# A change to a kernel

A Trainium2 kernel in raw Bass. Each change is traced through the code before it is run; then its result is given, and at the end why.

## The inputs

From the reference program:

~~~python
D_MODEL = 1024
BATCH = 1
SEQ = 512
DEPTH = 2
N_MIXERS = 2
EXPAND = 2
D_INNER = EXPAND * D_MODEL
EPS = 1e-6
GLA_HEADS = 4
GLA_KEY_DIM = D_MODEL // 2
GLA_DK = GLA_KEY_DIM // GLA_HEADS
GLA_DV = D_INNER // GLA_HEADS
GLA_GATE_RANK = 16
GLA_GATE_TAU = 16.0
GLA_CHUNK = 64
GLA_IN = 2 * GLA_KEY_DIM + 2 * D_INNER + GLA_GATE_RANK
S5_GROUP = 16
S5_GROUPS = D_INNER // S5_GROUP
S5_STATE = 64
S5_DT_MIN = 1e-3
S5_DT_MAX = 1e-1
S5_IN = 2 * D_INNER
N_GLA = (DEPTH + 1) // 2
N_S5 = DEPTH // 2
DEPTH_2 = 1
N_META = 16
ROPE_THETA = 10000.0
BLOCK_Q = 128
MLA_HEADS = 8
MLA_Q_RANK = 256
MLA_KV_RANK = 128
MLA_NOPE_DIM = 64
MLA_ROPE_DIM = 32
MLA_QK_DIM = MLA_NOPE_DIM + MLA_ROPE_DIM
MLA_V_DIM = 64
DSA_HEADS = 8
DSA_HEAD_DIM = 64
IDX_HEADS = 8
IDX_DIM = 64
TOPK_MAX = 256
MIX_WIDTH = MLA_HEADS * MLA_V_DIM + DSA_HEADS * DSA_HEAD_DIM
C_IN = sum(IN_SIZES)
D_FF_RAW = -(-8 * D_MODEL // 3)
D_FF = -(-D_FF_RAW // 256) * 256
_drawn_inputs = setup_inputs
def setup_inputs(seed=0):
    out = dict(first_inputs(seed))
    for name, value in second_inputs(seed + 1).items():
        if name != "x":
            out[name + "_2"] = value
    return out
def setup_inputs(seed=0):
    import zlib
    import numpy as np
    out = dict(_drawn_inputs(seed))
    spreads = {}
    factors = {'gla_norm': 3.199,
     'gla_head_gain': 5.782,
     's5_norm': 8.0,
     's5_lam_re': 8.0,
     's5_log_dt': 2.708,
     's5_b_re': 3.427,
     's5_b_im': 3.424,
     's5_c_re': 3.442,
     's5_c_im': 3.415,
     's5_b_glu': 8.0,
     'final_norm': 3.691,
     'attn_norm_g_2': 3.568,
     'mla_q_norm_g_2': 8.0,
     'mla_kv_norm_g_2': 8.0,
     'ffn_norm_g_2': 3.735,
     'final_norm_g_2': 2.783}
    for name, (base, spread) in spreads.items():
        noise = np.random.default_rng([zlib.crc32(name.encode()), seed]).standard_normal(out[name].shape)
        drawn = base * np.exp(spread * noise) if base else spread * noise
        out[name] = __import__('jax').numpy.asarray(drawn.astype(out[name].dtype))
    for name, factor in factors.items():
        out[name] = (out[name] * factor).astype(out[name].dtype)
    return out
~~~

## The kernel

This version passes the check below. Parts that the changes do not touch are left out, as marked.

~~~python
import math
from contextlib import ExitStack
import numpy as np
import concourse.bass as bass
from concourse import mybir
F32 = mybir.dt.float32
I32 = mybir.dt.int32
U32 = mybir.dt.uint32
F32R = mybir.dt.float32r
ALU = mybir.AluOpType
ACT = mybir.ActivationFunctionType
AX_X = mybir.AxisListType.X
P = 128
T = 512
D = 1024
KD = D // P
EPS = 1e-6
GH, GDK, GDV, GCH, GRANK, GTAU = 4, 128, 512, 64, 16, 16.0
DI = 2 * D
KI = DI // P
G_Q, G_K, G_V, G_Z, G_R = 0, 512, 1024, 3072, 5120
NPAIR = T // P
NCH = T // GCH
SG, SGRP, SP_ = 128, 16, 64
TB = 8
NB = T // TB
NB1 = NB + 1
# ... lines 28 to 36 stand in the diff
TPAD = 640
MH, MQR, MKR, MNOPE, MROPE, MV = 8, 256, 128, 64, 32, 64
MQK = MNOPE + MROPE
DH, DHD = 8, 64
TOPK = 128
# ... lines 42 to 53 left out
PV_GLA, PV_BG, PV_HG, PV_S5, PV_BGLU, PV_DS, PV_FIN, PV_ATT, PV_GQ, PV_GKV, PV_FFN, PV_FIN2, PV_N = \
# ... lines 55 to 93 left out
        self.t, self.loads, self.slot = t, loads, t % 2
class Plan:
    def __init__(self):
        self.loads, self.tiles, self.last_use, self.value = [], {}, [], []
        self.n, self.count = 0, [0] * NSLOT
        self.size = []
    def load(self, *parts):
        n = len(self.loads)
        self.size.append(max(at + int(np.prod(shape)) for _, at, shape, *_ in parts))
        self.loads.append(parts)
        self.count[n % NSLOT] += 16 * len(parts)
        self.value.append(self.count[n % NSLOT])
        self.last_use.append(None)
        return n
# ... lines 108 to 114 left out
def build(nc, a, out):
    w1 = a["gla_w_in"][0].rearrange("(k p) m -> p k m", p=P)
    wo1 = a["gla_w_out"][0].rearrange("(k p) m -> p k m", p=P)
    w2 = a["s5_w_in"][0].rearrange("(k p) m -> p k m", p=P)
    wg2 = a["s5_w_glu"][0].rearrange("(k p) m -> p k m", p=P)
# ... lines 120 to 127 left out
    plan = Plan()
    def pairs(stage, w, c0, n):
        for m in range(0, n, 2):
            ld = plan.load((w[:, :, c0 + m * P:c0 + (m + 2) * P], 0, (KD, 2 * P)))
            plan.tile(stage, ld)
            plan.tile(stage, ld)
    def singles(stage, w, n):
        for m in range(n):
            plan.tile(stage, plan.load((w[:, :, m * P:(m + 1) * P], 0, (KI, P))))
    def token_major(stage, w, c0, n, tiles):
        for m in range(n):
            lds = [plan.load((w[:, 4 * j:4 * j + 4, c0 + m * T:c0 + (m + 1) * T], 0, (4, T))) for j in range(2)]
            for _ in range(tiles):
                plan.tile(stage, *lds)
    pairs("gla_q", w1, G_Q, 4)
    pairs("gla_k", w1, G_K, 4)
    plan.tile("gla_r", plan.load((w1[:, :, G_R + GRANK - P:G_R + GRANK], 0, (KD, P))))
    token_major("gla_v", w1, G_V, 4, 2)
    pairs("gla_z", w1, G_Z, KI)
    singles("gla_out", wo1, KD)
# ... lines 148 to 167 stand in the diff
    plan.tile("ckv", ld)
    plan.tile("kr", ld)
    pairs("qs", w3, A_QS, 4)
    pairs("ks", w3, A_KS, 4)
    pairs("qi", w3, A_QI, 4)
    ld = plan.load((w3[:, :, A_KI:A_WI], 0, (KD, P), slice(0, 64)), (w3[:, :, A_KI:A_WI], 0, (KD, P), slice(64, P)),
                   (w3[:, :, A_WI:A_END], KD * P, (KD, 8)))
    plan.tile("ki", ld)
    plan.tile("wi", ld)
    token_major("vs", w3, A_VS, 1, 3)
    ld = plan.load((wuq, 0, (2, MH * MQK)))
    for _ in range(MH):
        plan.tile("uq", ld)
    ld = plan.load((wukv, 0, (MH * P,)))
    for _ in range(MH):
        plan.tile("ukn", ld)
    for _ in range(3):
        plan.tile("ukvv", ld)
    pairs("attn_out", wo3, 0, KD)
    for m in range(KF):
        ld = plan.load((wga[:, :, m * P:(m + 1) * P], 0, (KD, P)), (wup[:, :, m * P:(m + 1) * P], KD * P, (KD, P)))
        plan.tile("ffn_up", ld)
    for m in range(KD):
        plan.tile("ffn_down", *[plan.load((wdn[:, 11 * j:11 * j + 11, m * P:(m + 1) * P], 0, (11, P))) for j in range(2)])
    tiles = plan.tiles
# ... lines 193 to 199 left out
    SPLITS, VALS, split_at, val_at = {}, {}, 0, 0
    for name, k, counted in (("gla", KD, 1), ("gla2", KD, 1), ("o", KI, 1), ("s5", KD, 1), ("g", KI, 0), ("z", KI, 1),
                             ("attn", KD, 1), ("cq", 2, 1), ("ckv", 1, 1), ("oa", KD, 0), ("ffn", KD, 1), ("h", KF, 0)):
        SPLITS[name] = (split_at, k)
# ... lines 204 to 213 left out
    with ExitStack() as ctx:
# ... lines 215 to 219 left out
        def place(name, shape, at=None, dt=F32):
            size = int(np.prod(shape[1:])) * 4
            off = (top[0] if at is None else at) + 31 & -32
            t = nc.alloc_sbuf_tensor_at(name, list(shape), dt, offset=off)
            if at is None:
                top[0] = off + size
            ends.append(off + size)
            return t, off + size
# ... lines 228 to 231 left out
        ring_lo, _ = place("ring_lo", [P, NSLOT, SLOT], ring_off, F32R)
# ... lines 233 to 235 left out
        pv = keep("pv", [P, PV_N])
        pvr_off = top[0] + 31 & -32
        pvr = keep("pvr", [P, 2 * P])
        sq = keep("sq", [P, 2, T2])
        rsc = keep("rsc", [P, 8])
        rs1 = keep("rs1", [P, T])
# ... lines 242 to 245 left out
        XT = keep("XT", [P, KD, T])
        lo = top[0] + 31 & -32
        K1 = 1024
        HTh, _ = place("HTh", [P, KD, T], lo, F32R)
        HTl, _ = place("HTl", [P, KD, T], lo + 16 * K1, F32R)
        QG, _ = place("QG", [P, GH, T], lo + 32 * K1)
        KG, _ = place("KG", [P, GH, T], lo + 40 * K1)
        LA, _ = place("LA", [P, GH, T], lo + 48 * K1)
        ATT = LA
        KE, _ = place("KE", [P, NPAIR, GH * GDK], lo + 56 * K1)
        V, _ = place("V", [P, NPAIR, DI], lo + 64 * K1)
        xtok, _ = place("xtok", [P, NPAIR, D], lo + 64 * K1)
# ... lines 258 to 265 left out
        S, _ = place("S", [P, 3, GH * GDV], lo)
        O, _ = place("O", [P, KI, T], lo + 96 * K1)
        Ol, _ = place("Ol", [P, KI, T], lo + 96 * K1, F32R)
        Oh, _ = place("Oh", [P, KI, T], lo + 64 * K1, F32R)
        HT2h, _ = place("HT2h", [P, KD, T], lo + 32 * K1, F32R)
        HT2l, _ = place("HT2l", [P, KD, T], lo + 48 * K1, F32R)
        SZ, _ = place("SZ", [P, 2, T], lo)
        gmask, o = place("gmask", [P, T], lo + 128 * K1)
        dec, _ = place("dec", [P, GH, NCH], o)
# ... lines 275 to 284 left out
        r8f8, _ = place("r8f8", [P, 2, P], pvr_off)
# ... lines 286 to 294 left out
        U, _ = place("U", [P, KI, T], lo + 64 * K1)
        HT5h, _ = place("HT5h", [P, KD, T], lo + 96 * K1, F32R)
        HT5l, _ = place("HT5l", [P, KD, T], lo + 112 * K1, F32R)
        def factor_at(name, off):
            return place(name, [P, BG, TB * SGRP], off)[0]
        KM = [factor_at(f"KM{p_}", xt_off + 4 * K1 * p_) for p_ in range(2)]
        W1 = [factor_at("W10", lo), factor_at("W11", lo + 4 * K1), factor_at("W12", xt_off + 8 * K1)]
        M, o = place("M", [P, BG, NB1], xt_off + 12 * K1)
        assert o <= lo
        Bn = [factor_at(f"Bn{p_}", lo + (8 + 4 * p_) * K1) for p_ in range(2)]
        w_tmp = factor_at("w_tmp", lo + 16 * K1)
        WB = factor_at("WB", lo + 20 * K1)
        b_tmp = factor_at("b_tmp", lo + 26 * K1)
        M_tmp, _ = place("M_tmp", [P, BG, NB1], lo + 128 * K1)
        YB, YIN = sq[:, 0, 0:T], sq[:, 1, 0:T]
        SZ5 = [rs1[:, 0:T], ssq[:, 0:T]]
# ... lines 311 to 317 stand in the diff
        U2h, o = place("U2h", [P, KD, TPAD], o, F32R)
        U2l, att_lo = place("U2l", [P, KD, TPAD], o, F32R)
        o = u2_lo
        Km, o = place("Km", [P, MH, T2], o)
        Qm, o = place("Qm", [P, MH, T], o)
        PB, o = place("PB", [P, 3, TPAD], o)
        assert o <= att_lo
        OAh, _ = place("OAh", [P, KD, T], u2_lo, F32R)
        o = att_lo
        Vm, o = place("Vm", [P, 5, MH * MV], o)
        MT, _ = place("MT", [P, D], att_lo)
# ... lines 329 to 342 left out
        OAl, _ = place("OAl", [P, KD, T], oa_lo, F32R)
# ... lines 344 to 346 left out
        CK, _ = place("CK", [P, T2], o)
# ... lines 348 to 353 left out
        U3h, _ = place("U3h", [P, KD, T], xt_off, F32R)
        U3l, o = place("U3l", [P, KD, T], u2_lo, F32R)
        HF, _ = place("HF", [P, KF, T], o)
# ... lines 357 to 361 left out
        PS = ctx.enter_context(nc.psum_tensor("PS", [P, 4, 512], F32))
        PA = ctx.enter_context(nc.psum_tensor("PA", [P, 4, 512], F32))
        def sem(name):
            return ctx.enter_context(nc.semaphore(name))
        landed = [sem(f"landed{i}") for i in range(NSLOT)]
        tile_done = sem("tile_done")
        slot_free = [sem("slot_free0"), sem("slot_free1")]
        con_in, pv_in, x_in, wg_in, out_done = sem("con_in"), sem("pv_in"), sem("x_in"), sem("wg_in"), sem("out_done")
        pv_ps, pv_sb = sem("pv_ps"), sem("pv_sb")
        rs_ps = sem("rs_ps")
        squares_summed, half_used = sem("squares_summed"), sem("half_used")
        whi_ready, wlo_ready = sem("whi_ready"), sem("wlo_ready")
        val_ready, xhi_ready, xlo_ready = sem("val_ready"), sem("xhi_ready"), sem("xlo_ready")
        xT_ps, xT_sb = sem("xT_ps"), sem("xT_sb")
        sq_ready, sq_used, std_ready, rstd_ready, normed = (
            sem("sq_ready"), sem("sq_used"), sem("std_ready"), sem("rstd_ready"), sem("normed"))
        act_chain, dve_chain, pool_chain = sem("act_chain"), sem("dve_chain"), sem("pool_chain")
        wg_zero, gate_ps, gate_ev, gl_ready, la_ready, ex_ready, de_ready, kx_ready, qkg_ready, ke_ready = (
            sem("wg_zero"), sem("gate_ps"), sem("gate_ev"), sem("gl_ready"), sem("la_ready"), sem("ex_ready"),
            sem("de_ready"), sem("kx_ready"), sem("qkg_ready"), sem("ke_ready"))
        keT_ps, keT_sb, att_ps, att_sb, kv_ps, S_ready, o_ps, o_sb = (
            sem("keT_ps"), sem("keT_sb"), sem("att_ps"), sem("att_sb"), sem("kv_ps"), sem("S_ready"), sem("o_ps"), sem("o_sb"))
        par_in, gx_ready, tp_ready, pt_ps, pt_sb, pw_ready, sin_ready = (
            sem("par_in"), sem("gx_ready"), sem("tp_ready"), sem("pt_ps"), sem("pt_sb"), sem("pw_ready"), sem("sin_ready"))
        u_out = [sem(f"u_out{i}") for i in range(4)]
# ... lines 387 to 392 stand in the diff
            sem("km_ready"), sem("v_ps"), sem("m_ready"), sem("y_ps"), sem("y_sb"))
        frac_ready, rot_ready, dk_ready, rot_used, yd_ready, gelu_done = (
            sem("frac_ready"), sem("rot_ready"), sem("dk_ready"), sem("rot_used"), sem("yd_ready"), sem("gelu_done"))
        ident = con[:, C_ID:C_ID + P]
        ones = con[:, C_ONE:C_ONE + P]
        def read_out(eng, tile):
            eng.wait_ge(slot_free[tile.slot], tile.t // 2 + 1)
        mt_in, mt_ps, mt_sb, rt_in, pad_zero = sem("mt_in"), sem("mt_ps"), sem("mt_sb"), sem("rt_in"), sem("pad_zero")
        ro_ps, ro_read, roped, kr_copied, pb_zero = sem("ro_ps"), sem("ro_read"), sem("roped"), sem("kr_copied"), sem("pb_zero")
        score_ps, score_free, relu_ready, acc_used, max_ready, exp_ready, rsum_ready, p_ready = (
            sem("score_ps"), [sem("score_free0"), sem("score_free1")], sem("relu_ready"), sem("acc_used"), sem("max_ready"),
            sem("exp_ready"), sem("rsum_ready"), sem("p_ready"))
        pT_ps, pT_sb, pv_out_ps, oa_ready = sem("pT_ps"), sem("pT_sb"), sem("pv_out_ps"), sem("oa_ready")
        silu_ready, ot_ps, ot_sb = sem("silu_ready"), sem("ot_ps"), sem("ot_sb")
# ... lines 407 to 411 left out
        def split(ap, i):
# ... lines 413 to 433 left out
        def selection_rounds(kind, i, h):
            if kind == "mla":
                return i, 2 if i == 0 or h < 2 else 1
            return i + 1, {4: 1, 5: 1, 6: 2, 7: 2}.get(h, 0) if i + 1 < NPAIR else 0
        for i in range(NPAIR):
# ... lines 439 to 444 stand in the diff
        TWO_PI = 6.283185
        def by_block(ap):
            return ap.rearrange("p (n s) -> p s n", s=TB)
        def sn(ap):
# ... lines 449 to 453 left out
        def parts_view(n, shape, at=0):
            return slot_view(n, shape, at, ring_hi), slot_view(n, shape, at, ring_lo)
        def both(pair, *index):
            return tuple(x[index] for x in pair)
        WIDE = [name for name in NORMS if NORMS[name][2] >= 4]
        def summed(name, i):
            return sum(NORMS[other][2] - 2 for other in WIDE[:WIDE.index(name)]) + max(i, 1)
# ... lines 461 to 465 left out
        def scale_rows(width):
            return PA[:, 0:2, :].rearrange("p a b -> p (a b)")[:, 0:width]
        def low_parts(eng, n):
            if n in DVE_LOADS:
# ... lines 470 to 477 stand in the diff
                eng.wait_ge(xlo_ready, sum(SPLITS[name]))
            else:
                eng.wait_ge(normed, PLAIN[name] + NORMS[name][2])
        KV_ORDER = [(c, h) for tt in range(NPAIR) for h in range(GH) for c in (2 * tt, 2 * tt + 1) if c < NCH - 1]
        KV_COUNT = {ch: n + 1 for n, ch in enumerate(KV_ORDER)}
        def halves(ap, width):
            return ap.rearrange("p (h n) -> p h n", h=2)
        def pe_program(pe):
            def weights_in(n):
                low_parts(pe, n)
            def open_tile(tile):
                weights_in(tile.loads[0])
                if tile.t >= 2:
                    pe.wait_ge(slot_free[tile.slot], tile.t // 2)
# ... lines 492 to 495 left out
            def feature_tile(tile, weights, rhs, nk, width=T, rows=P, split=None):
                open_tile(tile)
                for k in range(nk):
                    if split:
                        pe.wait_ge(xlo_ready, SPLITS[split][0] + k + 1)
                    w, x = weights(k), rhs(k)
                    if width == T:
                        m = product(PS[0:rows, 2 * tile.slot, 0:T], w, x, k == 0, k == nk - 1)
                    else:
                        for h in range(2):
                            m = product(PS[0:rows, 2 * tile.slot + h, 0:HALF], w, tuple(y[:, h * HALF:(h + 1) * HALF] for y in x),
                                        k == 0, k == nk - 1)
                m.then_inc(tile_done, 1)
            def pair_stage(stage, rhs, width=T, split=None, then=None):
                first = tiles[stage][:2] if split else []
                for tile in first:
                    open_tile(tile)
                for k in range(KD if split else 0):
                    pe.wait_ge(xlo_ready, SPLITS[split][0] + k + 1)
                    for i, tile in enumerate(first):
# ... lines 516 to 518 left out
                        if k == KD - 1:
                            m.then_inc(tile_done, 1)
# ... lines 521 to 527 left out
            def single_stage(stage, rhs, split=None):
                for i, tile in enumerate(tiles[stage]):
                    w = parts_view(tile.loads[0], (KI, P))
                    feature_tile(tile, lambda k: both(w, slice(None), k), rhs, KI, split=split if i == 0 else None)
# ... lines 532 to 534 left out
            def token_stage(stage, x, ntiles):
                for i, tile in enumerate(tiles[stage]):
                    first = 2 * (i % ((ntiles + 1) // 2))
# ... lines 538 to 577 left out
            pe.transpose(PS[:, 0, 0:PV_N], pvr[0:PV_N, 0:P], con[0:PV_N, C_ID:C_ID + PV_N]).then_inc(pv_ps, 1)
# ... lines 579 to 638 left out
                            m = pe.matmul(dst[:, r], S[:, (c - 1) % 3, es], QG[:, h, c * GCH:(c + 1) * GCH],
                                          start=False, stop=c == 2 * tt + 1)
                    m.then_inc(o_ps, 1)
                    no += 1
            pair_stage("gla_z", lambda k: both((HT2h, HT2l), slice(None), k), split="gla2",
# ... lines 644 to 656 stand in the diff
                pe.wait_ge(small_in[b % 2], 16 * 7 * (b // 2 + 1))
                if b > 0:
                    pe.wait_ge(cz_sb, b)
                pe.transpose(PS[:, 3, 0:P], CN[:, b % 2, 0:P], ident)
                pe.transpose(PS[:, 3, P:2 * P], CN[:, b % 2, SP_:SP_ + P], ident).then_inc(c_ps, 1)
            def b_to_rows(b, h):
# ... lines 663 to 665 left out
                for g in range(4):
                    ins = pe.transpose(PS[:, 1, g * P:(g + 1) * P], Bn[b % 2][:, 4 * h + g, :], ident)
# ... lines 668 to 694 left out
            first = tiles["s5_u"][:S5_FIRST]
            open_tile(first[0])
            open_tile(first[1])
            w = parts_view(first[0].loads[0], (KD, 2 * P))
            for k in range(KD):
                pe.wait_ge(xlo_ready, SPLITS["s5"][0] + k + 1)
                for i in range(2):
                    ins = product(PS[:, 2 * first[i].slot, 0:T], both(w, slice(None), k, slice(i * P, (i + 1) * P)),
                                  both((HT5h, HT5l), slice(None), k), k == 0, k == KD - 1)
                    if k == KD - 1:
# ... lines 705 to 728 stand in the diff
                if len(beside) > 1:
                    dense(*beside[1], 0, 3)
                if b + 1 < NBATCH:
                    inside(b + 1)
                if len(beside) > 1:
                    dense(*beside[1], 3, 6)
# ... lines 735 to 743 stand in the diff
            for k in range(KD):
                m = pe.transpose(PA[:, 2, k * NM:(k + 1) * NM], MT[0:NM, k * P:(k + 1) * P], con[0:NM, C_ID:C_ID + NM])
            m.then_inc(mt_ps, 1)
            norm("attn", T2)
            U2 = (U2h, U2l)
            def queries(k):
                return both(U2, slice(None), k, slice(NM, T2))
            def keyed(k):
                return both(U2, slice(None), k, slice(0, T2))
            pair_stage("cq", queries, split="attn")
            w = parts_view(tiles["ckv"][0].loads[0], (KD, A_QS - A_CKV))
# ... lines 755 to 786 left out
            m.then_inc(tile_done, 1)
# ... lines 788 to 791 left out
            pe.wait_ge(xlo_ready, sum(SPLITS["cq"]))
# ... lines 793 to 797 left out
            pe.wait_ge(xlo_ready, sum(SPLITS["ckv"]))
# ... lines 799 to 803 left out
            for i, tile in enumerate(tiles["ukvv"]):
# ... lines 805 to 808 left out
                m.then_inc(tile_done, 1)
# ... lines 810 to 823 left out
            def with_values(m):
                kind, i, h = ATT_UNITS[m]
# ... lines 826 to 889 left out
        def act_program(act):
            chain = [0]
            def link(ins):
                chain[0] += 1
                ins.then_inc(act_chain, 1)
                act.wait_ge(act_chain, chain[0])
# ... lines 896 to 928 left out
            def split_weights(upto):
                while done[0] <= min(upto, len(plan.loads) - 1):
                    n = done[0]
                    done[0] += 1
                    act.wait_ge(landed[n % NSLOT], plan.value[n])
                    act.activation(ring_hi[:, n % NSLOT, 0:plan.size[n]], ring[:, n % NSLOT, 0:plan.size[n]], ACT.Copy)\
                        .then_inc(whi_ready, 1)
            def high(name, i, src, dst):
                if name in VALS:
                    act.wait_ge(val_ready, VALS[name] + i + 1)
                act.activation(dst, src, ACT.Copy).then_inc(xhi_ready, 1)
# ... lines 940 to 985 left out
            def value(i):
                tile = tiles["gla_v"][i]
                split_weights(tile.loads[-1] + 1)
                act.wait_ge(tile_done, tile.t + 1)
                tt = (i % 2) * 2
                act.activation(V[:, tt:tt + 2, (i // 2) * T:(i // 2 + 1) * T], PS[:, 2 * tile.slot:2 * tile.slot + 2, :], ACT.Copy)\
                    .then_inc(slot_free[tile.slot], 1)
# ... lines 993 to 995 left out
            for h in range(GH):
# ... lines 997 to 1003 left out
                act.activation(la_e[:], la_e[:], ACT.Ln, bias=con[:, C_ONE:C_ONE + 1]).then_inc(gl_ready, 1)
# ... lines 1005 to 1026 left out
            for tt in range(NPAIR):
                for h in range(GH):
                    act.wait_ge(o_ps, n + 1)
                    act.activation(O[:, 4 * h:4 * h + 4, tt * P:(tt + 1) * P],
                                   PA[:, 2 + n % 2, :].rearrange("p (e c) -> p e c", e=4), ACT.Copy).then_inc(o_sb, 1)
# ... lines 1032 to 1035 left out
            for i, tile in enumerate(tiles["gla_z"]):
# ... lines 1037 to 1040 left out
                if i >= 2:
                    act.wait_ge(val_ready, VALS["o"] + i - 1)
                act.wait_ge(tile_done, tile.t + 1)
                act.activation(SZ[:, i % 2, :], PS[:, 2 * tile.slot, :], ACT.Silu).then_inc(slot_free[tile.slot], 1)
                if i > 0:
                    high("o", i - 1, O[:, i - 1, :], Oh[:, i - 1, :])
            high("o", KI - 1, O[:, KI - 1, :], Oh[:, KI - 1, :])
            output_squares("gla_out", "s5", lambda k: XT[:, k, :])
            for i in range(KD):
                high("s5", i, sq[:, i % 2, 0:T], HT5h[:, i, :])
            def u_tile(m):
                tile = tiles["s5_u"][m]
                act.wait_ge(tile_done, tile.t + 1)
                act.activation(U[:, m, :], PS[:, 2 * tile.slot, :], ACT.Copy).then_inc(slot_free[tile.slot], 1)
                read_out(act, tile)
# ... lines 1056 to 1071 stand in the diff
                    act.wait_ge(w_ready, b - 1)
                act.activation(CZ[:, b % 2, :], PS[:, 3, 0:2 * P], ACT.Copy).then_inc(cz_sb, 1)
            def rotations_of(b):
                act.wait_ge(frac_ready, b + 1)
                act.activation(rot_s[:], rot_c[:], ACT.Sin, scale=sg2pi[:, 0:1]).then_inc(rot_ready, 1)
                act.wait_ge(rot_ready, 2 * b + 1)
                link(act.activation(rot_c[:], rot_c[:], ACT.Abs))
                act.activation(rot_c[:], rot_c[:], ACT.Sin, scale=-TWO_PI, bias=con[:, C_HPI:C_HPI + 1]).then_inc(rot_ready, 1)
                if b > 0:
                    act.wait_ge(m_ready, b)
                act.activation(dk[:, :, 1:NB1], r8f8[:, 0, b * BG:(b + 1) * BG].unsqueeze(2).broadcast_to([P, BG, NB]), ACT.Copy)\
                    .then_inc(dk_ready, 1)
            def b_rows(b, h):
# ... lines 1085 to 1087 left out
                act.activation(WB[:, 4 * h:4 * h + 4, :], PS[:, 1, :].rearrange("p (g m) -> p g m", g=4), ACT.Copy).then_inc(wb_sb, 1)
# ... lines 1089 to 1098 left out
            def outputs_of(b):
# ... lines 1100 to 1102 left out
                act.activation(YB, PA[:, 0, :], ACT.Copy).then_inc(y_sb, 1)
# ... lines 1104 to 1107 left out
            def gelu(b):
                act.wait_ge(yd_ready, b + 1)
                act.activation(U[:, b, :], U[:, b, :], ACT.Gelu_apprx_tanh).then_inc(gelu_done, 1)
            split_weights(S5_LOAD + 2)
            u_tile(0)
            u_tile(1)
            columns(0)
            columns(1)
            u_tile(2)
            b_rows(0, 0)
            b_rows(0, 1)
            u_tile(3)
            rotations_of(0)
            masked(0)
# ... lines 1122 to 1162 stand in the diff
            output_squares("s5_out", "fin", lambda k: XT[:, k, :])
            act.wait_ge(mt_ps, 1)
            act.activation(X2[:, :, 0:NM], PA[:, 2, 0:KD * NM].rearrange("p (k m) -> p k m", k=KD), ACT.Copy).then_inc(mt_sb, 1)
            act.wait_ge(mt_sb, 1)
            for i in range(KD):
# ... lines 1168 to 1171 left out
            def wide(tile, dst, rows=slice(0, P)):
                split_weights(tile.loads[-1] + 1)
                act.wait_ge(tile_done, tile.t + 1)
                act.activation(dst.rearrange("p (h n) -> p h n", h=2), PS[rows, 2 * tile.slot:2 * tile.slot + 2, 0:HALF], ACT.Copy)\
                    .then_inc(slot_free[tile.slot], 1)
# ... lines 1177 to 1196 left out
            act.wait_ge(tile_done, tile.t + 1)
            act.activation(WI[:], PS[:, 2 * tile.slot, 0:NPAIR * 8].rearrange("p (i h) -> p i h", i=NPAIR), ACT.Copy, scale=8 ** -0.5)\
                .then_inc(slot_free[tile.slot], 1)
            def values(stage, dst):
                for i, tile in enumerate(tiles[stage]):
                    split_weights(tile.loads[-1] + 1)
                    act.wait_ge(tile_done, tile.t + 1)
                    nb = 2 if i < 2 else 1
                    act.activation(dst[:, 2 * i:2 * i + nb, :], PS[:, 2 * tile.slot:2 * tile.slot + nb, :], ACT.Copy)\
                        .then_inc(slot_free[tile.slot], 1)
# ... lines 1207 to 1265 left out
        def dve_program(dve):
            chain = [0]
            def link(ins):
                chain[0] += 1
                ins.then_inc(dve_chain, 1)
                dve.wait_ge(dve_chain, chain[0])
            def low(name, i, src, hi, lo_):
                dve.wait_ge(xhi_ready, SPLITS[name][0] + i + 1)
                dve.tensor_tensor(lo_, src, hi.bitcast(F32), ALU.subtract).then_inc(xlo_ready, 1)
# ... lines 1275 to 1467 left out
            for i in range(KD + 1):
                if i < KD:
                    if i >= 2:
                        dve.wait_ge(xlo_ready, SPLITS["s5"][0] + i - 1)
                    stt(out=sn(sq[:, i % 2, 0:T]), in0=by_block(XT[:, i, :]), scalar=pv[:, PV_S5 + i:PV_S5 + i + 1],
                        in1=by_block(scale_rows(T)), op0=ALU.mult, op1=ALU.mult).then_inc(val_ready, 1)
# ... lines 1474 to 1485 left out
            def b_factors(b):
# ... lines 1487 to 1494 left out
                tt(Bn[p][:], Bn[p][:], b_tmp[:], ALU.add).then_inc(bf_ready, 1)
# ... lines 1496 to 1502 left out
            def scan(b):
# ... lines 1504 to 1521 left out
                tt(M[:], M[:], M_tmp[:], ALU.add).then_inc(m_ready, 1)
            def low_weights(n):
                at = slice(0, plan.size[n])
                dve.wait_ge(whi_ready, n + 1)
                tt(ring_lo[:, n % NSLOT, at], ring[:, n % NSLOT, at], ring_hi[:, n % NSLOT, at].bitcast(F32), ALU.subtract).then_inc(wlo_dve, 1)
# ... lines 1527 to 1529 left out
            b_factors(1)
            dve.wait_ge(xt_out, 16)
            link(dve.memset(M[:].rearrange("p g n -> p (g n)"), 0.0))
            for b in range(NBATCH):
# ... lines 1534 to 1556 stand in the diff
            low("z", KI - 1, Z[:, KI - 1, :], Zh[:, KI - 1, :], Zl[:, KI - 1, :])
            dve.wait_ge(xt_in, 16)
            for i, tile in enumerate(tiles["s5_out"]):
                dve.wait_ge(tile_done, tile.t + 1)
                tt(by_block(XT[:, i, :]), by_block(XT[:, i, :]), sn(PS[:, 2 * tile.slot, :]), ALU.add).then_inc(slot_free[tile.slot], 1)
                sum_squares("fin", i - 1)
            for tile in tiles["s5_out"][-2:]:
                read_out(dve, tile)
            norm("fin", lambda k: XT[:, k, :], lambda k: X2[:, k, NM:T2], PV_FIN, T, then=lambda k: sum_squares("attn", k - 1, T2))
# ... lines 1566 to 1578 left out
            for stage in ROT_STAGES:
                if stage == "qm":
                    dve.wait_ge(tile_done, tiles["vs"][-1].t + 1)
# ... lines 1582 to 1584 left out
                for j, (x, lo_row, hi_row, t0, c, tile) in enumerate(rotations(stage)):
# ... lines 1586 to 1594 left out
                    tt(x[r, :], x[r, :], ro[r, n % 2, 0:width], ALU.add).then_inc(roped, 1)
            n_idx = n_att = 0
            def output(m):
                kind, i, h = ATT_UNITS[m]
# ... lines 1599 to 1604 left out
            for n, (kind, i, h) in enumerate(UNITS):
# ... lines 1606 to 1629 left out
                bias = cb if kind == "mla" else selb[:, 0:nk]
# ... lines 1631 to 1671 left out
        def pool_program(pool):
# ... lines 1673 to 1678 left out
            def split_weights(upto):
                while done[0] <= min(upto, len(plan.loads) - 1):
                    n = done[0]
                    done[0] += 1
                    if n in DVE_LOADS:
                        continue
                    at = slice(0, plan.size[n])
                    pool.wait_ge(whi_ready, n + 1)
                    pool.tensor_tensor(ring_lo[:, n % NSLOT, at], ring[:, n % NSLOT, at], ring_hi[:, n % NSLOT, at].bitcast(F32),
                                       ALU.subtract).then_inc(wlo_ready, 1)
                    low_parts(pool, n)
# ... lines 1690 to 1698 left out
            def link(ins):
                chain[0] += 1
                ins.then_inc(pool_chain, 1)
                pool.wait_ge(pool_chain, chain[0])
            for b in range(NBATCH):
# ... lines 1704 to 1713 left out
                pool.tensor_tensor(W1[b % 3][:], W1[b % 3][:], w_tmp[:], ALU.add).then_inc(w_ready, 1)
                pool.wait_ge(w_ready, b + 1)
            split_weights(tiles["s5_out"][-1].loads[0])
            pool.wait_ge(tile_done, tiles["s5_out"][-1].t + 1)
# ... lines 1718 to 1720 left out
            pool.wait_ge(tile_done, tiles["ukvv"][-1].t + 1)
# ... lines 1722 to 1730 left out
        def sp_program(sp):
            def factor_loads(b):
                gs = slice(b * BG, (b + 1) * BG)
                if b == 0:
                    sp.wait_ge(tile_done, tiles["gla_z"][-1].t + 1)
                if b >= 2:
                    sp.wait_ge(c_ps, b - 1)
                    sp.wait_ge(bf_ready, b - 1)
                here = small_in[b % 2]
                for k, name in enumerate(("s5_c_re", "s5_c_im", "s5_c_re")):
                    sp.dma_start(CN[:, b % 2, k * SP_:(k + 1) * SP_], a[name][0, gs].rearrange("g i p -> (g i) p")).then_inc(here, 16)
                for k in range(2):
                    for r, name in enumerate(("s5_b_re", "s5_b_im")):
                        rows = slice(((r + k) % 2) * SP_, ((r + k) % 2 + 1) * SP_)
                        sp.dma_start(BZ[rows, b % 2, k], a[name][0, gs].rearrange("g p j -> p g j")).then_inc(here, 16)
            def read_back(b):
                sp.wait_ge(y_out, 16 * TB * (b + 1))
                if b > 0:
                    sp.wait_ge(yd_ready, b)
                sp.dma_start(YIN, y_dram[b * P:(b + 1) * P, :]).then_inc(y_in, 16)
            def u_loads(b):
                sp.wait_ge(u_out[b % 4], 16 * (b // 4 + 1))
                if b >= 2:
                    sp.wait_ge(y_ps, b - 1)
                src = u_dram[b * P:(b + 1) * P, :].rearrange("(g j) (s n) -> s j g n", g=BG, s=TB)
                for s in range(TB):
                    sp.dma_start(UB[s * SGRP:(s + 1) * SGRP, b % 2], src[s]).then_inc(ub_in[b % 2], 16)
            def beside_batch(b):
                if 1 <= b and b + 1 < NBATCH:
                    u_loads(b + 1)
                if b + 3 < NBATCH:
                    factor_loads(b + 3)
                if b > 0:
# ... lines 1764 to 1769 stand in the diff
                        sp.wait_ge(half_used, HALVES.index(n - NSLOT) + 1)
                    else:
                        sp.wait_ge(tile_done, plan.last_use[n - NSLOT] + 1)
                for src, at, shape, *cols in parts:
                    dst = slot_view(n, shape, at)
                    sp.dma_start(dst[:, :, cols[0]] if cols else dst, src).then_inc(landed[n % NSLOT], 16)
                if n == S5_LOAD:
                    factor_loads(0)
                    factor_loads(1)
                if n == S5_LOAD + 2:
                    sp.wait_ge(val_ready, VALS["s5"] + KD)
                    sp.dma_start(xt_dram.rearrange("(k p) n -> p k n", p=P), XT[:]).then_inc(xt_out, 16)
                if n == S5_LOAD + 3:
# ... lines 1783 to 1799 stand in the diff
            sp.wait_ge(out_done, 16 * NPAIR)
        block = ctx.enter_context(nc.Block())
        @block.tensor
        def _(pe):
# ... lines 1804 to 1830 left out
~~~

## The check

Each version is built for the chip and then run in the instruction-level simulator with its race detector on. The run must end, and the outputs must be finite and agree with the reference within bounds. A version can fail by a data race, a semaphore race, a deadlock, NaN or inf, wrong values, a read of memory that it has not written, or a refusal by the build. The simulator fills memory that was never written with NaN and refuses most reads of bytes that still belong to an earlier tile.

## Change 1, to the kernel above

~~~diff
--- before.py
+++ after.py
@@ -28,9 +28,12 @@
 BG = 8
 NBATCH = SG // BG
 S5_FIRST = 4
-BESIDE = {b: (("s5_z", b), ("s5_z", b + 1)) if b % 2 == 0 else (("s5_u", b + 3), ("s5_u", b + 4)) for b in range(12)}
-BESIDE[13] = (("s5_z", 12),)
-S5_LAST = (13, 14, 15)
+GA = 8
+DENSE = [tile for j in range(6) for tile in (("s5_u", 4 + 2 * j), ("s5_u", 5 + 2 * j), ("s5_z", 2 * j), ("s5_z", 2 * j + 1))]
+DENSE += [("s5_z", m) for m in range(12, 16)]
+BESIDE = [DENSE[3 * b:3 * b + 3] for b in range(8)] + [DENSE[24:26], DENSE[26:28]]
+BESIDE += [[None, ("glu_a", 0)]] + [[("glu_a", 2 * j + 1), ("glu_a", 2 * j + 2)] for j in range(5)]
+S5_LAST = [("glu_a", m) for m in range(11, 16)]
 NM = 16
 T2 = T + NM
 HALF = T2 // 2
@@ -148,20 +151,27 @@
     s5_load = {}
     def s5_tile(stage, m):
         if (stage, m // 2) not in s5_load:
-            c0 = (0 if stage == "s5_u" else DI) + (m // 2) * 2 * P
-            s5_load[stage, m // 2] = plan.load((w2[:, :, c0:c0 + 2 * P], 0, (KD, 2 * P)))
+            c0 = (DI if stage == "s5_z" else 0) + (m // 2) * 2 * P
+            w = wg2[:, 0:GA] if stage == "glu_a" else w2
+            s5_load[stage, m // 2] = plan.load((w[:, :, c0:c0 + 2 * P], 0, (KD, 2 * P)))
         plan.tile(stage, s5_load[stage, m // 2])
     for m in range(S5_FIRST):
         s5_tile("s5_u", m)
     for b in range(NBATCH):
-        for stage, m in BESIDE.get(b, ()):
-            s5_tile(stage, m)
-    for m in S5_LAST:
-        s5_tile("s5_z", m)
+        for tile in BESIDE[b]:
+            if tile:
+                s5_tile(*tile)
+    for stage, m in S5_LAST:
+        s5_tile(stage, m)
     S5_LOAD = s5_load["s5_u", 0]
-    assert sorted(s5_load.values()) == list(range(S5_LOAD, S5_LOAD + KI))
-    DVE_LOADS = range(S5_LOAD + 3, S5_LOAD + KI)
-    singles("s5_glu", wg2, KI)
+    S5_END = S5_LOAD + KI + KD
+    assert sorted(s5_load.values()) == list(range(S5_LOAD, S5_END)) and GA == KD
+    s5_used = [sum(plan.last_use[n] < tiles_[0].t for n in range(S5_END)) for tiles_ in
+               [[plan.tiles[tile[0]][tile[1]] for tile in BESIDE[b] if tile] for b in range(NBATCH)]]
+    LOWS = [range(s5_used[b - 1] + 3 if b else S5_LOAD + 3, s5_used[b] + 3) for b in range(NBATCH)]
+    DVE_LOADS = range(LOWS[0].start, LOWS[-1].stop)
+    assert DVE_LOADS.stop <= S5_END
+    pairs("s5_glu", wg2[:, GA:], 0, KI)
     singles("s5_out", wo2, KD)
     pairs("cq", w3, A_CQ, 2)
     ld = plan.load((w3[:, :, A_CKV:A_QS], 0, (KD, A_QS - A_CKV)))
@@ -311,7 +321,10 @@
         Z, _ = place("Z", [P, KI, T], lo + 32 * K1)
         Zl, _ = place("Zl", [P, KI, T], lo + 32 * K1, F32R)
         Ul, _ = place("Ul", [P, KI, T], lo + 64 * K1, F32R)
-        Uh, _ = place("Uh", [P, KI, T], lo, F32R)
+        Uh, _ = place("Uh", [P, KI - GA, T], lo, F32R)
+        UAh, _ = place("UAh", [P, GA, T], lo + 96 * K1, F32R)
+        UAl, _ = place("UAl", [P, GA, T], lo + 112 * K1, F32R)
+        ygate, _ = place("ygate", [P, T], lo + 128 * K1)
         Zh, _ = place("Zh", [P, KI, T], lo + 96 * K1, F32R)
         X2, o = place("X2", [P, KD, T2], lo)
         u2_lo = o
@@ -387,6 +400,7 @@
         ub_in, y_out, y_in = [sem("ub_in_even"), sem("ub_in_odd")], sem("y_out"), sem("y_in")
         z_out, z_in, xt_out, xt_in = [sem("z_out0"), sem("z_out1")], sem("z_in"), sem("xt_out"), sem("xt_in")
         km_zero, gz_ready, wlo_dve = sem("km_zero"), sem("gz_ready"), sem("wlo_dve")
+        part_in, sig_ready = [sem("part_in0"), sem("part_in1")], sem("sig_ready")
         small_in = [sem("small_in0"), sem("small_in1")]
         c_ps, cz_sb, bf_ready, b_ps, wb_sb, w_ready, k_ps, km_ready, v_ps, m_ready, y_ps, y_sb = (
             sem("c_ps"), sem("cz_sb"), sem("bf_ready"), sem("b_ps"), sem("wb_sb"), sem("w_ready"), sem("k_ps"),
@@ -439,6 +453,7 @@
             assert TOPK // 8 == sum(selection_rounds(*u)[1] for u in UNITS if u[0] != "idx" and selection_rounds(*u)[0] == i)
         ATT_UNITS = [u for u in UNITS if u[0] != "idx"]
         z_dram = nc.dram_tensor("z_gates", (DI, T), F32, kind="Internal").ap()
+        g_dram = nc.dram_tensor("glu_parts", (DI, T), F32, kind="Internal").ap()
         xt_dram = nc.dram_tensor("xt_rest", (D, T), F32, kind="Internal").ap()
         u_dram = nc.dram_tensor("u_by_block", (DI, T), F32, kind="Internal").ap()
         y_dram = nc.dram_tensor("y_by_block", (DI, T), F32, kind="Internal").ap()
@@ -470,8 +485,8 @@
                 eng.wait_ge(wlo_dve, n - DVE_LOADS.start + 1)
             else:
                 eng.wait_ge(wlo_ready, n + 1 - (len(DVE_LOADS) if n >= DVE_LOADS.stop else 0))
-        def step_load(b):
-            return tiles[BESIDE[b][0][0]][BESIDE[b][0][1]].loads[0]
+        def fresh(i):
+            return (UAh[:, i, :], UAl[:, i, :]) if i < GA else (Uh[:, i - GA, :], Ul[:, i, :])
         HEAD_WITH = {0: 0, 2: 1, 6: 2, 10: 3}
         def norm_applied(eng, name):
             if name in SPLITS:
@@ -644,13 +659,17 @@
                        then=lambda i: norm(f"head{HEAD_WITH[i]}", T) if i in HEAD_WITH else None)
             single_stage("gla_out", lambda k: both((Oh, Ol), slice(None), k), split="o")
             norm("s5", T)
-            def dense(tile, m, k0, k1):
+            def dense(stage, m, k0, k1):
+                tile = tiles[stage][m]
                 if k0 == 0:
                     open_tile(tile)
                 w = parts_view(tile.loads[0], (KD, 2 * P))
                 for k in range(k0, k1):
+                    if stage == "glu_a" and m == 0:
+                        pe.wait_ge(xlo_ready, SPLITS["g"][0] + k + 1)
+                    x = fresh(k) if stage == "glu_a" else both((HT5h, HT5l), slice(None), k)
                     ins = product(PS[:, 2 * tile.slot, 0:T], both(w, slice(None), k, slice((m % 2) * P, (m % 2 + 1) * P)),
-                                  both((HT5h, HT5l), slice(None), k), k == 0, k == KD - 1)
+                                  x, k == 0, k == KD - 1)
                 if k1 == KD:
                     ins.then_inc(tile_done, 1)
             def c_to_columns(b):
@@ -705,24 +724,24 @@
                         ins.then_inc(tile_done, 1)
             c_to_columns(0)
             c_to_columns(1)
-            dense(first[2], 2, 0, KD)
+            dense("s5_u", 2, 0, KD)
             b_to_rows(0, 0)
-            dense(first[3], 3, 0, 4)
+            dense("s5_u", 3, 0, 4)
             b_to_rows(0, 1)
-            dense(first[3], 3, 4, KD)
+            dense("s5_u", 3, 4, KD)
             inside(0)
             for b in range(NBATCH):
-                beside = [(tiles[stage][m], m) for stage, m in BESIDE.get(b, ())]
+                beside = BESIDE[b]
                 if b + 2 < NBATCH:
                     c_to_columns(b + 2)
-                if beside:
+                if beside[0]:
                     dense(*beside[0], 0, 1)
                 additions(b)
-                if beside:
+                if beside[0]:
                     dense(*beside[0], 1, 4)
                 if b + 1 < NBATCH:
                     b_to_rows(b + 1, 0)
-                if beside:
+                if beside[0]:
                     dense(*beside[0], 4, KD)
                 if b + 1 < NBATCH:
                     b_to_rows(b + 1, 1)
@@ -735,9 +754,15 @@
                 outputs(b)
                 if len(beside) > 1:
                     dense(*beside[1], 6, KD)
-            for m in S5_LAST:
-                dense(tiles["s5_z"][m], m, 0, KD)
-            single_stage("s5_glu", lambda k: both((Uh, Ul), slice(None), k), split="g")
+                if len(beside) > 2:
+                    dense(*beside[2], 0, KD)
+            for stage, m in S5_LAST:
+                dense(stage, m, 0, KD)
+            for i, tile in enumerate(tiles["s5_glu"]):
+                w = parts_view(tile.loads[0], (KD, 2 * P))
+                if i == 0:
+                    pe.wait_ge(xlo_ready, sum(SPLITS["g"]))
+                feature_tile(tile, lambda k: both(w, slice(None), k, slice((i % 2) * P, (i % 2 + 1) * P)), lambda k: fresh(GA + k), KI - GA)
             single_stage("s5_out", lambda k: both((Zh, Zl), slice(None), k), split="z")
             norm("fin", T)
             pe.wait_ge(mt_in, 16)
@@ -1056,16 +1081,20 @@
                 if m >= 4:
                     act.wait_ge(u_out[m % 4], 16 * (m // 4))
                 act.dma_start(u_dram[m * P:(m + 1) * P, :], U[:, m, :]).then_inc(u_out[m % 4], 16)
-            def z_tile(m):
-                tile = tiles["s5_z"][m]
+            def resting_tile(stage, m):
+                tile = tiles[stage][m]
                 act.wait_ge(tile_done, tile.t + 1)
-                if m >= 2:
-                    act.wait_ge(z_out[m % 2], 16 * (m // 2))
-                act.activation(SZ5[m % 2], PS[:, 2 * tile.slot, :], ACT.Silu).then_inc(slot_free[tile.slot], 1)
+                n = m if stage == "s5_z" else KI + m
+                if n >= 2:
+                    act.wait_ge(z_out[n % 2], 16 * (n // 2))
+                act.activation(SZ5[n % 2], PS[:, 2 * tile.slot, :], ACT.Silu if stage == "s5_z" else ACT.Copy)\
+                    .then_inc(slot_free[tile.slot], 1)
                 read_out(act, tile)
-                act.dma_start(z_dram[m * P:(m + 1) * P, :], SZ5[m % 2]).then_inc(z_out[m % 2], 16)
+                act.dma_start((z_dram if stage == "s5_z" else g_dram)[m * P:(m + 1) * P, :], SZ5[n % 2]).then_inc(z_out[n % 2], 16)
             def tile_out(stage, m):
-                u_tile(m) if stage == "s5_u" else z_tile(m)
+                u_tile(m) if stage == "s5_u" else resting_tile(stage, m)
+            def part_load(m):
+                act.dma_start(SZ5[m % 2], g_dram[m * P:(m + 1) * P, :]).then_inc(part_in[m % 2], 16)
             def columns(b):
                 act.wait_ge(c_ps, b + 1)
                 if b >= 2:
@@ -1122,41 +1151,54 @@
             for b in range(NBATCH):
                 if b > 0:
                     outputs_of(b - 1)
-                    for stage, m in BESIDE.get(b - 1, ())[1:]:
+                    for stage, m in BESIDE[b - 1][1:]:
                         tile_out(stage, m)
+                if b == GA + 2:
+                    act.wait_ge(gelu_done, GA)
+                    for i in range(GA):
+                        high("g", i, U[:, i, :], fresh(i)[0])
                 if b + 2 < NBATCH:
                     columns(b + 2)
-                split_weights(min(S5_LOAD + 3 + b, S5_LOAD + KI))
+                split_weights(s5_used[b] + 2)
                 if b + 1 < NBATCH:
                     b_rows(b + 1, 0)
-                for stage, m in BESIDE.get(b, ())[:1]:
-                    tile_out(stage, m)
+                if BESIDE[b][0]:
+                    tile_out(*BESIDE[b][0])
                 if b + 1 < NBATCH:
                     b_rows(b + 1, 1)
                     rotations_of(b + 1)
                     masked(b + 1)
-                if b in (6, 10, 14):
-                    for i in range(b - 6, b - 2):
+                if b in (6, 9, 13):
+                    for i in {6: range(4), 9: range(4, 8), 13: range(8, 12)}[b]:
                         gelu(i)
             outputs_of(NBATCH - 1)
+            for stage, m in BESIDE[NBATCH - 1][1:]:
+                tile_out(stage, m)
             act.wait_ge(gelu_done, 12)
-            for i in range(12):
-                high("g", i, U[:, i, :], Uh[:, i, :])
-            z_tile(S5_LAST[0])
+            for i in range(GA, 12):
+                high("g", i, U[:, i, :], fresh(i)[0])
+            def last_out(m):
+                split_weights(tiles["glu_a"][m].loads[0] + 1)
+                tile_out("glu_a", m)
+            last_out(11)
+            last_out(12)
             for b in range(12, NBATCH):
                 gelu(b)
             act.wait_ge(gelu_done, NBATCH)
             for i in range(12, NBATCH):
-                high("g", i, U[:, i, :], Uh[:, i, :])
-            for m in S5_LAST[1:]:
-                z_tile(m)
+                high("g", i, U[:, i, :], fresh(i)[0])
+            for m in range(13, KI):
+                last_out(m)
+            for i in range(2):
+                act.wait_ge(z_out[i], 16 * KI)
+                part_load(i)
             for i, tile in enumerate(tiles["s5_glu"]):
                 split_weights(tile.loads[-1] + 1)
-                if i >= 2:
-                    act.wait_ge(val_ready, VALS["z"] + i - 1)
-                act.wait_ge(tile_done, tile.t + 1)
-                act.activation(sq[:, i % 2, 0:T], PS[:, 2 * tile.slot, :], ACT.Sigmoid, bias=pv[:, PV_BGLU + i:PV_BGLU + i + 1])\
-                    .then_inc(slot_free[tile.slot], 1)
+                read_out(act, tile)
+                act.activation(sq[:, i % 2, 0:T], sq[:, i % 2, 0:T], ACT.Sigmoid, bias=pv[:, PV_BGLU + i:PV_BGLU + i + 1])\
+                    .then_inc(sig_ready, 1)
+                if i + 2 < KI:
+                    part_load(i + 2)
                 if i > 0:
                     high("z", i - 1, Z[:, i - 1, :], Zh[:, i - 1, :])
             high("z", KI - 1, Z[:, KI - 1, :], Zh[:, KI - 1, :])
@@ -1534,23 +1576,37 @@
                 scan(b)
                 if b + 1 < NBATCH:
                     turns(b + 1)
-                if DVE_LOADS.start + b in DVE_LOADS:
-                    low_weights(DVE_LOADS.start + b)
+                if b == GA + 2:
+                    for i in range(GA):
+                        low("g", i, U[:, i, :], *fresh(i))
+                for n in LOWS[b]:
+                    low_weights(n)
                 if b + 2 < NBATCH:
                     b_factors(b + 2)
                 if b > 0:
                     add_skip(b - 1)
             add_skip(NBATCH - 1)
             dve.wait_ge(y_ps, NBATCH)
-            for i in range(KI):
-                low("g", i, U[:, i, :], Uh[:, i, :], Ul[:, i, :])
+            for i in range(GA, KI):
+                low("g", i, U[:, i, :], *fresh(i))
             dve.wait_ge(z_in, 16)
             for i, tile in enumerate(tiles["s5_glu"]):
-                dve.wait_ge(xlo_ready, SPLITS["g"][0] + i + 1)
-                link(tt(rs1[:], Uh[:, i, :].bitcast(F32), Ul[:, i, :].bitcast(F32), ALU.add))
-                tt(Z[:, i, :], Z[:, i, :], rs1[:], ALU.mult).then_inc(gz_ready, 1)
+                if i < GA:
+                    y = U[:, i, :]
+                else:
+                    dve.wait_ge(xlo_ready, SPLITS["g"][0] + i + 1)
+                    if i > GA:
+                        dve.wait_ge(gz_ready, i)
+                    link(tt(ygate[:], fresh(i)[0].bitcast(F32), fresh(i)[1].bitcast(F32), ALU.add))
+                    y = ygate[:]
+                tt(Z[:, i, :], Z[:, i, :], y, ALU.mult).then_inc(gz_ready, 1)
                 dve.wait_ge(gz_ready, i + 1)
-                read_out(dve, tile)
+                dve.wait_ge(tile_done, tile.t + 1)
+                dve.wait_ge(part_in[i % 2], 16 * (i // 2 + 1))
+                if i >= 2:
+                    dve.wait_ge(val_ready, VALS["z"] + i - 1)
+                tt(sq[:, i % 2, 0:T], PS[:, 2 * tile.slot, :], SZ5[i % 2], ALU.add).then_inc(slot_free[tile.slot], 1)
+                dve.wait_ge(sig_ready, i + 1)
                 tt(Z[:, i, :], Z[:, i, :], sq[:, i % 2, 0:T], ALU.mult).then_inc(val_ready, 1)
                 if i > 0:
                     low("z", i - 1, Z[:, i - 1, :], Zh[:, i - 1, :], Zl[:, i - 1, :])
@@ -1764,6 +1820,7 @@
                     read_back(b - 1)
             for tt in range(NPAIR):
                 sp.dma_start(xtok[:, tt, :], a["x"][0, tt * P:(tt + 1) * P, :]).then_inc(x_in, 16)
+            batches = 0
             for n, parts in enumerate(plan.loads):
                 if n >= NSLOT:
                     if n - NSLOT in HALVES:
@@ -1783,17 +1840,19 @@
                     u_loads(0)
                     u_loads(1)
                     factor_loads(2)
-                if S5_LOAD + 4 <= n < S5_LOAD + KI:
-                    beside_batch(n - S5_LOAD - 4)
-                if n == S5_LOAD + KI:
-                    for b in range(KI - 4, NBATCH):
-                        beside_batch(b)
+                while S5_LOAD + 4 <= n < S5_END and batches < NBATCH and s5_used[batches] + 3 <= n + 1:
+                    beside_batch(batches)
+                    batches += 1
+                if n == S5_END - 1:
+                    while batches < NBATCH:
+                        beside_batch(batches)
+                        batches += 1
                     read_back(NBATCH - 1)
                     sp.wait_ge(y_ps, NBATCH)
-                    sp.dma_start(XT[:], xt_dram.rearrange("(k p) n -> p k n", p=P)).then_inc(xt_in, 16)
                     for i in range(2):
                         sp.wait_ge(z_out[i], 16 * KI // 2)
                     sp.dma_start(Z[:], z_dram.rearrange("(k p) n -> p k n", p=P)).then_inc(z_in, 16)
+                    sp.dma_start(XT[:], xt_dram.rearrange("(k p) n -> p k n", p=P)).then_inc(xt_in, 16)
             for tt in range(NPAIR):
                 sp.wait_ge(ot_sb, tt + 1)
                 sp.dma_start(out[0, tt * P:(tt + 1) * P, :], OT[:, tt, :]).then_inc(out_done, 16)
~~~

### Trace

1. Hunks in order.
- Constants: `DENSE` has 28 tiles. `BESIDE[0..7]` hold three each, 8 and 9 two each, 10 is `[None, glu_a 0]`, 11 to 15 two `glu_a` each. `S5_LAST` is `glu_a` 11 to 15.
- Plan: `glu_a` loads, `S5_END`, `s5_used`, `LOWS`, a longer `DVE_LOADS`, and `s5_glu` by pairs.
- Buffers: `Uh` shrinks to 8 blocks, with `UAh`, `UAl` and `ygate` new. Semaphores `part_in` and `sig_ready` and DRAM `g_dram` are new. `step_load` goes and `fresh` comes.
- PE: `dense` by stage, a third tile, and the `s5_glu` loop over 8 k.
- ACT: `resting_tile`, `part_load`, highs of g at b = 10, gelu at 6, 9, 13, and an in-place sigmoid.
- DVE: lows of g at b = 10, `LOWS`, and PSUM plus reloaded part.
- SP: batch steps keyed to `s5_used`, and XT reloaded after Z.

2. Plan indices, relative to `S5_LOAD`. The S5 tiles run u0..u3 (0..3), DENSE (4..31), glu_a (32..47). Every pair sharing a load is adjacent, so load L serves tiles 2L and 2L+1, giving 24 loads = KI + KD, and the range assertion holds. `s5_used` is floor(first tile / 2): 2,3,5,6,8,9,11,12,14,15,16,16,17,18,19,20. `LOWS` becomes {3,4},{5},{6,7},{8},{9,10},{11},{12,13},{14},{15,16},{17},{18},{},{19},{20},{21},{22}. The stop is 23 ≤ 24, so that assertion holds too. Load 23 falls to Pool.

3. Are low parts ready when PE needs them? Batch 0 has tiles 4,5,6 and needs loads 2 and 3. Load 3 is lowered after `scan(0)`, and its tile is the third, issued after `outputs(0)`. Batch 4 has tiles 16,17,18: load 8 comes from `LOWS[3]`, load 9 from `LOWS[4]` before the third tile. Batch 6 needs 11, 11, 12, with 11 from `LOWS[5]`. Batch 15 needs 20 and 21, both lowered by iteration 14. ACT splits up to `s5_used[b] + 2`, exactly the end of `LOWS[b]`. For load 23, `low_parts` subtracts `len(DVE_LOADS)` and Pool reaches it after its batch loop, which uses none of these weights. This ordering is consistent.

4. PSUM slots with three tiles. The third tile of batch b reuses the first one's slot and waits `slot_free[tile.slot]`. ACT frees the first tile between `b_rows(b + 1, 0)` and `b_rows(b + 1, 1)`, before needing `outputs(b)`. Tiles two and three leave after `outputs_of(b)`. PE issues the third tile without any ACT step beyond that, so no circular wait appears. Dense tiles sit in banks 0 and 2; column and row transposes use banks 3 and 1.

5. SP placement. NSLOT is not printed; the old and new placements both fit three. `beside_batch(b)` fires at n = 4,5,7,8,10,11,13,14,16,17, then 10 and 11 both at 18, then 19,20,21,22. Can the double step at 18 block? `u_loads(12)` waits `y_ps` 11, and `read_back(10)` waits for `outputs_of(10)` at the start of ACT iteration 11. Up to there ACT wants at most load 18 and PE load 16. Load 19 is first split in iteration 12. At n = 23, `read_back(15)`, `y_ps` 16 and `z_out` 128 need only loads up to 22. ACT asks for load 24 at `last_out(14)`, after these can all have passed. No stall is found.

6. Batch 10, the new dependency. `UAh` and `UAl` (lo+96K to 128K) lie exactly on `HT5h` and `HT5l`. The last reader is z15, in `BESIDE[9]`. ACT at b = 10 first runs `tile_out` of z15 with `act.wait_ge(tile_done, tile.t + 1)`, then writes `UAh`. DVE writes `UAl` after `xhi_ready`, so it inherits that order. `gelu_done` 8 is issued at b = 9, needing `yd_ready` 8 from DVE iteration 8. PE `dense("glu_a", 0, 0, 3)` now waits on DVE after `scan(10)` and `turns(11)`. Could `turns(11)` need `inside(11)`? Its body is left out. The printed ACT side runs `rotations_of(11)` before `masked(11)`, after row transposes already issued by PE, so nothing shown closes a cycle.

7. `z_out` counts. n runs 0..31. Each DMA of one parity waits `16 * (n // 2)`, the full count of its predecessors, so no wait can be met by mixed increments. SP's 128 means all eight z DMAs of that parity. ACT's `16 * KI` = 256 means all sixteen, after which `part_load(i)` reads DRAM already landed and overwrites an `SZ5` buffer whose outgoing DMA is complete.

8. The GLU loop. At i = 0 DVE waits `tile_done` and `part_in[0]` 16, and adds one PSUM and one SBUF operand, legal by the Trainium skill's PSUM page (at most one PSUM tensor). ACT's `read_out` sees that add's `slot_free`, runs the sigmoid, and reloads `SZ5[0]` for i = 2, whose old bytes DVE has consumed. DVE waits `sig_ready` before the product. At i = 2 `val_ready` VALS["z"]+1 guards `sq[:, 0]`. At i = 15 `part_in[1]` 128 equals eight loads. High z of i-1 follows sigmoid i, and DVE's low z of i-1 follows product i, so both advance. YB and YIN in `sq` were finished through `add_skip(15)`.

9. `ygate` shares lo+128K with `M_tmp`. `scan(15)` finishes before `y_ps` 16, given that PE's outputs use M, and DVE waits that. Reuse of `ygate` for i > 8 waits `gz_ready` i, the previous product. The same-engine read after write goes through `link`. For i < 8, `U[:, i, :]` stays unmodified, since `Ul` is written only for i ≥ 8.

10. `Zh` covers `UAh` and `UAl`. Its first write is in ACT's GLU loop, after ACT saw `tile_done` of glu_a 15, their last reader. The new `Uh` reaches lo+16K, over W10, W11 and both Bn buffers. ACT writes it only after `outputs_of(15)`, past PE's last reads of those factors. `Z` at lo+32K still follows `y_ps` 16.

11. Arithmetic: `glu_a` sums k 0..7 with `wg2[:, 0:GA]`, and `s5_glu` sums k 8..15 with `wg2[:, GA:]` against `fresh(GA + k)`. The column pair index `i % 2` matches the loads, and the bias is added once. Whether a left-out line still names `step_load` cannot be seen.

12. Weighing: no printed line yields a race, a circular wait or a wrong sum. The riskiest new access is the write of `UAh` over `HT5h` in batch 10, closed by ACT's `tile_done` wait for z15. The residual risk is the unseen body of `turns`. The forecast is that the version passes.

Verdict before the run: it passes the check (chance of passing: 84 in 100).

### Result

The version passed the check. It also gave the right result on a Trainium2 chip.

## Why change 1 passed

A near version deadlocked:

~~~text
DeadlockException: Deadlock detected!
simulate(): machine quiescent with 42 timeline(s) still parked — deadlock:
  core 0 I-10518: parked on SemWait { wait: SyncWait { sync_type: semaphore, id: 174, ant_name: Some("gsum_ready"), wait_mode: sem_ge_imm, wait_value: Some(3), wait_reg: None }, receive_overhead_ns: 8 }
  core 0 I-13067: parked on SemWait { wait: SyncWait { sync_type: semaphore, id: 103, ant_name: Some("tile_done"), wait_mode: sem_ge_imm, wait_value: Some(92), wait_reg: None }, receive_overhead_ns: 11 }
[cut]
~~~

From that version to this one:

~~~diff
--- before.py
+++ after.py
@@ -401,5 +401,5 @@
         z_out, z_in, xt_out, xt_in = [sem("z_out0"), sem("z_out1")], sem("z_in"), sem("xt_out"), sem("xt_in")
         km_zero, gz_ready, wlo_dve = sem("km_zero"), sem("gz_ready"), sem("wlo_dve")
-        part_in, gsum_ready, sig_ready = [sem("part_in0"), sem("part_in1")], sem("gsum_ready"), sem("sig_ready")
+        part_in, sig_ready = [sem("part_in0"), sem("part_in1")], sem("sig_ready")
         small_in = [sem("small_in0"), sem("small_in1")]
         c_ps, cz_sb, bf_ready, b_ps, wb_sb, w_ready, k_ps, km_ready, v_ps, m_ready, y_ps, y_sb = (
@@ -1195,5 +1195,5 @@
             for i, tile in enumerate(tiles["s5_glu"]):
                 split_weights(tile.loads[-1] + 1)
-                act.wait_ge(gsum_ready, i + 1)
+                read_out(act, tile)
                 act.activation(sq[:, i % 2, 0:T], sq[:, i % 2, 0:T], ACT.Sigmoid, bias=pv[:, PV_BGLU + i:PV_BGLU + i + 1])\
                     .then_inc(sig_ready, 1)
@@ -1606,5 +1606,5 @@
                 if i >= 2:
                     dve.wait_ge(val_ready, VALS["z"] + i - 1)
-                tt(sq[:, i % 2, 0:T], PS[:, 2 * tile.slot, :], SZ5[i % 2], ALU.add).then_inc(gsum_ready, 1)
+                tt(sq[:, i % 2, 0:T], PS[:, 2 * tile.slot, :], SZ5[i % 2], ALU.add).then_inc(slot_free[tile.slot], 1)
                 dve.wait_ge(sig_ready, i + 1)
                 tt(Z[:, i, :], Z[:, i, :], sq[:, i % 2, 0:T], ALU.mult).then_inc(val_ready, 1)
~~~

The easiest place to break is the moved evacuation of the `s5_glu` tiles. Before the change ACT read PSUM and freed the slot. Now DVE reads it, so the freeing must come behind DVE's read, and here DVE's add does it: `tt(sq[:, i % 2, 0:T], PS[:, 2 * tile.slot, :], SZ5[i % 2], ALU.add).then_inc(slot_free[tile.slot], 1)`. PE's `open_tile` waits `slot_free[tile.slot]` for `tile.t // 2` before it overwrites the bank, and ACT's `read_out(act, tile)` waits `tile.t // 2 + 1` before the sigmoid. One increment serves both.

The near version's add raised `gsum_ready` instead. The stages before S5 hold 41 tiles and S5 holds 48, so the GLU tiles begin at t = 89. Tile 89 (slot 1) and tile 90 (slot 0) open on frees made by earlier tiles. Tile 91 needs `slot_free[1]` at 45, and the 45th free is tile 89's, which never came. The message fits: `tile_done` 92 is tile 91's completion, likely awaited by DVE at i = 2, and `gsum_ready` 3 is ACT's wait at i = 2. The PE wait lies in the cut part, so that link is likely. The deciding rule, one free per tile, comes from the code.

The overlay of `UAh` on `HT5h` is held by ACT's `tile_done` wait for z15.

The trace in hindsight. Step 8 carried the forecast: it follows the add's `slot_free` to ACT's sigmoid, the line that differs in the near version. It does not mention PE's `open_tile`, which needs the same increment, so it closes only half of that risk. The recounts agree: the `s5_used` list, the `LOWS` sets, 24 loads, `z_out` 128 and 256, `part_in[1]` 128. Step 6 left the body of `turns` open and step 11 a possible remaining use of `step_load`. The pass shows that neither breaks the build or stalls the run. Step 5 rested on an unprinted NSLOT, and the pass shows no stall there.

To carry over. When the reader of a PSUM tile moves to another engine, check that the semaphore on which the matmul side waits for that slot is raised behind the new reader's read, once per tile, and count to the first tile that needs a free from the moved stage.
